# A change to a kernel

A Trainium2 kernel in Tile. Each change is traced through the code before it is run; then its result is given, and at the end why.

## The inputs

From the reference program:

~~~python
D_MODEL = 1024
BATCH = 1
SEQ = 512
DEPTH = 1
DEC_BATCH = 1
DEC_SEQ = 1024
PAST_LEN = 128
HEAD_DIM = 64
N_Q_HEADS = 8
N_KV_HEADS = 2
GROUP = N_Q_HEADS // N_KV_HEADS
ATTN_W = N_Q_HEADS * HEAD_DIM
KV_W = N_KV_HEADS * HEAD_DIM
POOL_WINDOWS = (2, 4, 8, 16)
POOL_CH = 128
POOL_W = POOL_CH * len(POOL_WINDOWS)
MIX_W = ATTN_W + POOL_W
IN_W = ATTN_W + 2 * KV_W + POOL_W
D_FF = 4 * D_MODEL
PLE_DIM = 256
GRID_W = 64
ROPE_THETA = 10000.0
ROPE_PAIRS = HEAD_DIM // 4
Q_BLOCK = 128
EPS = 1e-6
kernel_name = "hybrid_gqa_pool_encoder"
_drawn_inputs = setup_inputs
def setup_inputs(seed: int = 0) -> dict:
    key = jax.random.key(seed)
    ks = jax.random.split(key, 20)
    f32 = jnp.float32
    def nrm(k, shape, scale):
        return jax.random.normal(k, shape, f32) * scale
    def gain(k, shape):
        return 1.0 + 0.05 * jax.random.normal(k, shape, f32)
    return {
        "x_prompt": nrm(ks[0], (BATCH, SEQ, D_MODEL), 1.0),
        "x_sample": nrm(ks[1], (DEC_BATCH, DEC_SEQ, D_MODEL), 1.0),
        "p_prompt": nrm(ks[2], (DEPTH, BATCH, SEQ, PLE_DIM), 1.0),
        "p_sample": nrm(ks[3], (DEPTH, DEC_BATCH, DEC_SEQ, PLE_DIM), 1.0),
        "norm_mix_g": gain(ks[4], (DEPTH, D_MODEL)),
        "w_in": nrm(ks[5], (DEPTH, D_MODEL, IN_W), D_MODEL ** -0.5),
        "q_norm_g": gain(ks[6], (DEPTH, HEAD_DIM)),
        "k_norm_g": gain(ks[7], (DEPTH, HEAD_DIM)),
        "w_pool": nrm(ks[8], (DEPTH, len(POOL_WINDOWS), POOL_CH, POOL_CH), POOL_CH ** -0.5),
        "pool_scale": gain(ks[9], (DEPTH, POOL_W)),
        "w_out": nrm(ks[10], (DEPTH, MIX_W, D_MODEL), MIX_W ** -0.5),
        "norm_mlp_g": gain(ks[11], (DEPTH, D_MODEL)),
        "w_up": nrm(ks[12], (DEPTH, D_MODEL, D_FF), D_MODEL ** -0.5),
        "w_down": nrm(ks[13], (DEPTH, D_FF, D_MODEL), D_FF ** -0.5),
        "norm_ple_g": gain(ks[14], (DEPTH, D_MODEL)),
        "w_ple_gate": nrm(ks[15], (DEPTH, D_MODEL, D_MODEL), D_MODEL ** -0.5),
        "w_ple_proj": nrm(ks[16], (DEPTH, PLE_DIM, D_MODEL), PLE_DIM ** -0.5),
        "final_norm_g": gain(ks[17], (D_MODEL,)),
    }
def setup_inputs(seed=0):
    import zlib
    import numpy as np
    out = dict(_drawn_inputs(seed))
    spreads = {}
    factors = {'q_norm_g': 8.0, 'k_norm_g': 8.0, 'norm_ple_g': 24.969}
    for name, (base, spread) in spreads.items():
        noise = np.random.default_rng([zlib.crc32(name.encode()), seed]).standard_normal(out[name].shape)
        drawn = base * np.exp(spread * noise) if base else spread * noise
        out[name] = __import__('jax').numpy.asarray(drawn.astype(out[name].dtype))
    for name, factor in factors.items():
        out[name] = (out[name] * factor).astype(out[name].dtype)
    return out
~~~

## The kernel

This version passes the check below. Parts that the changes do not touch are left out, as marked.

~~~python
import math
from collections import deque
from contextlib import ExitStack
import concourse.bass as bass
import concourse.tile as tile
from concourse import mybir
from concourse._compat import with_exitstack
F32 = mybir.dt.float32
F32R = mybir.dt.float32r
AF = mybir.ActivationFunctionType
ALU = mybir.AluOpType
AX = mybir.AxisListType
PSUM = bass.MemoryType.PSUM
DRAM = bass.MemoryType.DRAM
NOSYNC = mybir.DependencyInfo(mybir.DependencyClass.NoSync, mybir.DependencyReason.DATA)
P = 128
D = 1024
KD = D // P
EPS = 1e-6
NQ, NKV, HD = 8, 2, 64
NH = NQ + NKV
WINDOWS = (2, 4, 8, 16)
PAD = 8
SEQS = ((0, 8), (8, 4))
NT = 12
NF = 32
CH = 512
# ... lines 28 to 35 stand in the diff
    class pe:
        @staticmethod
        def matmul(*a, **k):
            last_pe[0] = nc.tensor.matmul(*a, **k).ins
        @staticmethod
        def transpose(*a, **k):
            last_pe[0] = nc.tensor.transpose(*a, **k).ins
    def load(dst, src):
        ins = sy.dma_start(dst, src).ins
        if last_pe[0] is not None:
# ... lines 46 to 51 stand in the diff
    dram = ctx.enter_context(tc.tile_pool(name="dram", bufs=1, space=DRAM))
    pst = ctx.enter_context(tc.tile_pool(name="pst", bufs=2, space=PSUM))
    eng = mybir.EngineType
    ctx.enter_context(tc.manual_schedule(engines={eng.PE, eng.Activation, eng.DVE, eng.Pool}))
    def slot(shape, dt, name):
        n = math.prod(shape[1:])
        full = slots.tile([P, SLOT], dt, tag="s", name=name)
        v = full[:, 0:n]
        if len(shape) == 3:
            v = v.rearrange("p (a b) -> p a b", a=shape[1])
        elif len(shape) == 4:
            v = v.rearrange("p (a b c) -> p a b c", a=shape[1], b=shape[2])
        return v
    def tp_ps(name):
        return pst.tile([P, CH], F32, tag="tp", name=name)
    def psum_tags(**tags):
        pool = tc.alloc_tile_pool(name="ps_" + "_".join(tags), bufs=1, space=PSUM, reuse_waits="tile")
        def get(tag, name):
            return pool.tile([P, tags[tag][0] * CH], F32, tag=tag, name=name, bufs=tags[tag][1])
        return get, pool.release
    mhalf = const.tile([P, NH], F32, name="mhalf")
    gp.memset(mhalf, -0.5)
    def rstd_of(ss, eps, name, n=1):
        r = small.tile([P, NH], F32, tag="rstd", name=name, bufs=6)
        gp.tensor_scalar(r[:, :n], ss[:, :n], eps, None, op0=ALU.add)
        gp.tensor_tensor(r[:, :n], r[:, :n], mhalf[:, :n], op=ALU.pow)
        return r
# ... lines 79 to 85 stand in the diff
        raw = slot([P, KD, P], F32, f"xt{t}")
        for part in parts:
            load(raw[:, part], xT[t][:, part])
        return raw
    def split_x(t, raw, part=slice(0, KD)):
        if part.start == 0:
            xt[t] = [slot([P, KD, P], F32R, f"x{t}_{i}") for i in range(2)]
        hi, lo = (x[:, part] for x in xt[t])
        sc.copy(hi, raw[:, part])
        ve.tensor_tensor(lo, raw[:, part], as32(hi), op=ALU.subtract)
    def load_xn(t):
        nat = slot([P, D], F32, f"xn{t}")
        load(nat, xn[t * P:(t + 1) * P, :])
        return nat
    def stat_x(t, nat):
        ss = small.tile([P, 1], F32, tag="ss", name=f"ssx{t}")
        sc.activation(nat, nat, AF.Square, scale=1.0 / math.sqrt(D), accum_out=ss)
        rx[t] = rstd_of(ss, EPS, f"rx{t}")
    rx = {}
    w2raw = {}
    gmix_sb = const.tile([P, KD], F32, name="gmix_sb")
    def load_w(k):
        raw = slot([P, D], F32, f"w1r{k}")
        load(raw, w1[k])
        if k % 2 == 0:
            w2raw[k // 2] = slot([P, 2, 256], F32, f"w2r{k}")
            load(w2raw[k // 2], w2[k // 2])
            w2t = slot([P, 2, 2, 256], F32R, f"w2_{k}")
            W2[k], W2[k + 1] = [[w2t[:, b, i] for i in range(2)] for b in range(2)]
        W1[k] = [slot([P, D], F32R, f"w1_{k}_{i}") for i in range(2)]
        return raw, w2raw[k // 2][:, k % 2]
    def split_w(k, raws):
        g = gmix_sb[:, k:k + 1]
        for r, W in zip(raws, (W1[k], W2[k])):
            sc.activation(W[0], r, AF.Copy, scale=g)
            ve.scalar_tensor_tensor(W[1], r, g, as32(W[0]), op0=ALU.mult, op1=ALU.subtract)
    load(gmix_sb, g_mix)
    head, tail = slice(0, 2), slice(2, KD)
    x0 = load_x(0, (head,))
    raws = [load_w(0)]
    load(x0[:, tail], xT[0][:, tail])
# ... lines 127 to 131 left out
    for k in range(1, KD):
        if k + 1 < KD:
            raws.append(load_w(k + 1))
        split_w(k, raws[k])
        if k == 1:
            split_x(1, x1)
    n0, n1 = load_xn(0), load_xn(1)
    x2, n2 = load_x(2), load_xn(2)
    stat_x(0, n0)
    stat_x(1, n1)
    id_sb = const.tile([P, P], F32, name="id_sb")
# ... lines 143 to 148 stand in the diff
    load(edge_sb, edge)
    csr = slot([P, 2, 8, 32], F32, "csr")
    load(csr, cs)
    tab = {}
    for nm, g in (("q", q_g), ("k", k_g)):
        graw = small.tile([P, HD], F32, tag="graw", name=f"g{nm}", bufs=2)
        load(graw, g)
        if nm == "k":
            gp.tensor_scalar(graw, graw, 8.0, None, op0=ALU.mult)
        tb = slot([P, 2, 8, HD], F32, f"tab{nm}")
        for i in range(2):
            gp.tensor_tensor(
                tb[:, i].rearrange("p a (b c) -> p a b c", b=2),
                graw.rearrange("p (b c) -> p b c", b=2).unsqueeze(1).to_broadcast([P, 8, 2, 32]),
                csr[:, i].unsqueeze(2).to_broadcast([P, 8, 2, 32]), op=ALU.mult)
            tab[nm, i] = tb[:, i]
    def transpose4(dst, src):
        for i in range(4):
            pe.transpose(dst[:, i * P:(i + 1) * P], src[:, i * P:(i + 1) * P], id_sb)
    zs = {}
    def mm_k(t, k):
        if k == 0:
            zs[t] = ps("z", f"z{t}")
        z = zs[t]
        for i, (x_, w_) in enumerate(((0, 0), (0, 1), (1, 0))):
            st, sp = (k == 0 and i == 0), (k == KD - 1 and i == 2)
            x = xt[t][x_][:, k, :]
            pe.matmul(z[:, 0:512], x, W1[k][w_][:, 0:512], start=st, stop=sp)
            pe.matmul(z[:, 512:1024], x, W1[k][w_][:, 512:1024], start=st, stop=sp)
            pe.matmul(z[:, 1024:1280], x, W2[k][w_], start=st, stop=sp)
    ks, vs, uT = {}, {}, {}
    def start_chunk(c):
        ks[c] = [slot([P, NKV, CH], F32R, f"ks{c}_{i}") for i in range(2)]
        vs[c] = slot([P, 4, NKV, P], F32R, f"vs{c}")
    def start_u(c):
        two = [slot([P, 2, CH + 2 * PAD], F32, f"uT{c}{i}") for i in range(2)]
        uT[c] = two
        for i in range(2):
            if c != 1:
                gp.memset(two[i][:, :, 0:PAD], 0.0)
            if c != 0:
                gp.memset(two[i][:, :, PAD + CH:], 0.0)
    ev = {}
    def evac(t, s):
        j = t - SEQS[s][0]
        c, b = t // 4, t % 4
        z = zs.pop(t)
        xt.pop(t)
        r = rx.pop(t)[:, 0:1]
        s1 = slot([P, D], F32, f"ea{t}")
# ... lines 199 to 209 left out
        ve.tensor_tensor(a, qz, qz, op=ALU.mult)
        hs = small.tile([P, NH], F32, tag="hs", name=f"hs{t}", bufs=2)
        ve.tensor_reduce(hs, a, axis=AX.X, op=ALU.add)
# ... lines 213 to 216 left out
        ve.tensor_tensor(qz, qz, hr.unsqueeze(2).to_broadcast([P, NH, HD]), op=ALU.mult)
        for dst, i in ((a, 0), (qz, 1)):
# ... lines 219 to 228 left out
    def turn_u(t):
# ... lines 230 to 232 left out
        up = tp_ps(f"up{t}")
# ... lines 234 to 243 left out
    def turn_qk(t):
        c, b = t // 4, t % 4
        _, qd, kd, _ = ev.pop(t)
# ... lines 247 to 253 left out
        for e in range(2):
            h0, l0 = (0, HD) if e == 0 else (HD, 0)
            sc.copy(qs[h0:h0 + HD, :, e, :], qpv[h0:h0 + HD])
            ve.tensor_tensor(qs[l0:l0 + HD, :, e, :], qpv[h0:h0 + HD], as32(qs[h0:h0 + HD, :, e, :]),
                             op=ALU.subtract)
        sy.dma_start(qs_d[t], as32(qs).rearrange("p i e t -> p (i e t)"))
        kpv = kp[:, 0:NKV * P].rearrange("p (g t) -> p g t", g=NKV)
        kh, kl = ks[c]
        sc.copy(kh[:, :, b * P:(b + 1) * P], kpv)
        ve.tensor_tensor(kl[:, :, b * P:(b + 1) * P], kpv, as32(kh[:, :, b * P:(b + 1) * P]), op=ALU.subtract)
    wpt = slot([P, 2, 4 * P], F32R, "wp")
    wp = [wpt[:, i].rearrange("p (a b) -> p a b", a=4) for i in range(2)]
    wpr = slot([P, 4, P], F32, "wpr")
    load(wpr, w_pool)
    sc.copy(wp[0], wpr)
    gp.tensor_tensor(wp[1], wpr, as32(wp[0]), op=ALU.subtract)
    def pool_window(c, g):
        w, W_ = WINDOWS[g], CH + 2 * PAD
        src = uT[c][g // 2][:, g % 2]
        ab = slot([P, 2, W_], F32, f"win{c}{g}")
        cur, oth = ab[:, 0], ab[:, 1]
        lo, hi, h = 1, W_, 1
        gp.tensor_tensor(cur[:, lo:hi], src[:, lo - 1:hi - 1], src[:, lo:hi], op=ALU.add)
        yield
        while 2 * h < w:
            lo, hi = lo + h, hi - h
            gp.tensor_tensor(oth[:, lo:hi], cur[:, lo - h:hi - h], cur[:, lo + h:hi + h], op=ALU.add)
            cur, oth, h = oth, cur, 2 * h
            yield
        for at, e, here in ((PAD, 0, c != 1), (PAD + CH - h, PAD, c != 0)):
            if here:
                gp.tensor_tensor(cur[:, at:at + h], cur[:, at:at + h], edge_sb[:, g, e:e + h], op=ALU.mult)
        dd = cur[:, PAD:PAD + CH]
        gp.tensor_scalar(dd, dd, 1.0 / w, 1.0, op0=ALU.mult, op1=ALU.mult)
        yield
        gp.tensor_tensor(dd, dd, src[:, PAD:PAD + CH], op=ALU.subtract)
        yield
        dhl = slot([P, 2, CH], F32R, f"dhl{c}{g}")
        gp.tensor_scalar(dhl[:, 0], dd, 1.0, 1.0, op0=ALU.mult, op1=ALU.mult)
        yield
        gp.tensor_tensor(dhl[:, 1], dd, as32(dhl[:, 0]), op=ALU.subtract)
        products.append((c, g, dhl))
    products, windows = [], deque()
    def pool_step():
        while windows:
            try:
                return next(windows[0])
            except StopIteration:
                windows.popleft()
                return
    def pool_product(c, g, dhl):
        py = tp_ps(f"py{c}{g}")
        for i, (w_, d_) in enumerate(three([w[:, g, :] for w in wp], [dhl[:, 0], dhl[:, 1]])):
            pe.matmul(py, w_, d_, start=i == 0, stop=i == 2)
# ... lines 308 to 324 stand in the diff
        mm_k(0, k)
        mm_k(1, k - 1)
    evac(0, 0)
    mm_k(1, KD - 1)
    evac(1, 0)
    split_x(2, x2)
    stat_x(2, n2)
    nxt = load_x(3), load_xn(3)
    rotary(0)
    for t in range(2, NT):
        if t % 4 == 0:
            start_chunk(t // 4)
        for k in range(KD):
# ... lines 338 to 345 left out
            if k == 2 and t + 1 < NT:
                split_x(t + 1, nxt[0])
                stat_x(t + 1, nxt[1])
                if t + 2 < NT:
# ... lines 350 to 354 left out
            if k == 2 and t in (5, 8):
                windows.extend(pool_window(t // 4 - 1, g) for g in range(4))
            if k == 4 and products:
                pool_product(*products.pop(0))
            if k > 1:
                pool_step()
            if t == NT - 1 and k == 5:
# ... lines 362 to 364 left out
    ps, ps_free = psum_tags(s=(2, 2), acc=(1, 2))
    fill = deque()
    WO = {}
    hT = {}
    def load_wo(k):
        WO[k] = slot([P, D], F32, f"wor{k}")
        load(WO[k], w_out[k * P:(k + 1) * P, :])
    def split_wo(k):
        raw, WO[k] = WO[k], [slot([P, D], F32R, f"wo{k}_{i}") for i in range(2)]
        sc.copy(WO[k][0], raw)
        gp.tensor_tensor(WO[k][1], raw, as32(WO[k][0]), op=ALU.subtract)
    class Unit:
# ... lines 377 to 385 left out
        def score(self, j):
            hq, nch = self.g * 4 + j, self.nc
            S = ps("s", f"S{self.id}{j}")
            for c in range(nch):
                for i in range(2):
                    pe.matmul(S[:, c * CH:(c + 1) * CH], qsb[self.t][:, hq, :], ks[self.t0 // 4 + c][i][:, self.g, :],
                              start=i == 0, stop=i == 1)
            nm = small.tile([P, 1], F32, tag="nm", name=f"nm{self.id}{j}")
            ve.tensor_reduce(nm, S[:, :nch * CH], axis=AX.X, op=ALU.max, negate=True)
            self.S[j] = S, nm
        def soften(self, j):
            S, nm = self.S.pop(j)
            for c in range(self.nc):
                if j % 2 == 0:
                    self.pr[j // 2, c] = slot([P, 2, CH], F32, f"pr{self.id}{j}{c}")
                sc.activation(self.pr[j // 2, c][:, j % 2], S[:, c * CH:(c + 1) * CH], AF.Exp, bias=nm,
                              accum_out=self.sums[:, j, c:c + 1])
        def norm(self, j):
            rr = small.tile([P, 1], F32, tag="rr", name=f"rr{self.id}{j}")
            if self.nc == 2:
                ve.tensor_tensor(rr, self.sums[:, j, 0:1], self.sums[:, j, 1:2], op=ALU.add)
                ve.reciprocal(rr, rr)
            else:
                ve.reciprocal(rr, self.sums[:, j, 0:1])
            for c in range(self.nc):
                p = self.pr[j // 2, c][:, j % 2]
                gp.tensor_scalar(p, p, rr, 1.0, op0=ALU.mult, op1=ALU.mult)
        def turn(self, kt):
            tp = tp_ps(f"tp{self.id}{kt}")
            c, b = kt // 4, kt % 4
            for j in range(4):
                pe.transpose(tp[:, j * P:(j + 1) * P], self.pr[j // 2, c][:, j % 2, b * P:(b + 1) * P], id_sb)
            self.pt[kt] = tp
        def split(self, kt):
            tp, self.pt[kt] = self.pt[kt], slot([P, 2, CH], F32R, f"pt{self.id}{kt}")
            sc.copy(self.pt[kt][:, 0], tp)
            ve.tensor_tensor(self.pt[kt][:, 1], tp, as32(self.pt[kt][:, 0]), op=ALU.subtract)
        def weigh(self, kt):
            if kt == 0:
                self.o = ps("acc", f"o{self.id}")
            v = vs[self.t0 // 4 + kt // 4][:, kt % 4, self.g, :]
            pt = self.pt.pop(kt)
# ... lines 428 to 430 left out
        def finish(self):
            g, o = self.g, self.o
            ob = slot([P, D], F32, f"ob{self.id}")
            oc = ob[:, 512:768].rearrange("p (i t) -> p i t", i=2)
            sc.copy(ob[0:HD, 0:512], o[HD:P])
            ov = o.rearrange("p (i e t) -> p i e t", i=2, e=2)
            obv = ob[:, 0:512].rearrange("p (i e t) -> p i e t", i=2, e=2)
            for e in range(2):
# ... lines 439 to 483 stand in the diff
    def load_k():
        ks[2] = [slot([P, NKV, CH], F32R, f"ksr{i}") for i in range(2)]
        for d_, x in zip(kv_d, ks[2]):
            load(flat(x), d_)
    def load_v():
        vs[2] = slot([P, 4, NKV, P], F32R, "vsr")
        load(flat(vs[2]), kv_d[2])
    def product():
        pool_product(*products.pop(0))
# ... lines 493 to 500 stand in the diff
        if j == 0:
# ... lines 502 to 511 stand in the diff
        if last:
            last[0].soften(last[1])
        fresh = turning.pop(0) if turning else []
        if cur:
            cur.score(j)
        if last:
            last[0].norm(last[1])
# ... lines 519 to 525 stand in the diff
            un_.turn(kt)
        for un_, kt in fresh:
# ... lines 528 to 581 stand in the diff
            raw = slot([P, D], F32, f"w{nm}r{f}")
            load(raw, src)
            W.append(raw)
        WM[f] = W
    def split_mlp(f):
        for i, nm in enumerate("ud"):
            raw = WM[f][i]
            hl = [slot([P, D], F32R, f"w{nm}{i}_{f}") for i in range(2)]
            sc.copy(hl[0], raw)
            gp.tensor_tensor(hl[1], raw, as32(hl[0]), op=ALU.subtract)
            WM[f][i] = hl
    def up(f, c):
        pu = tp_ps(f"pu{f}{c}")
        for k in range(KD):
            sl = slice(k * P, (k + 1) * P)
            for i, (w_, m_) in enumerate(three([w[:, sl] for w in WM[f][0]], [mt(c, 0, k), mt(c, 1, k)])):
                pe.matmul(pu, w_, m_, start=k == 0 and i == 0, stop=k == KD - 1 and i == 2)
        a = small.tile([P, CH], F32, tag="ra", name=f"ra{f}{c}", bufs=1)
        r = slot([P, 2, CH], F32R, f"r{f}{c}")
        sc.activation(a, pu, AF.Relu)
        sc.activation(r[:, 0], a, AF.Square)
        gp.tensor_tensor(a, a, a, op=ALU.mult)
        rr_[f, c] = r
# ... lines 605 to 746 stand in the diff
    x = np.concatenate([f["x_sample"][0], f["x_prompt"][0]], 0)
    p = np.concatenate([f["p_sample"][0, 0], f["p_prompt"][0, 0]], 0)
    def tiles_T(a):
        return a.reshape(NT, P, a.shape[1] // P, P).transpose(0, 3, 2, 1)
    perm = np.concatenate([np.arange(0, 16), np.arange(32, 48), np.arange(16, 32), np.arange(48, 64)])
    w = f["w_in"][0]
    cols = np.concatenate([h_ * HD + perm for h_ in range(NH)] + [np.arange(NH * HD, 1280)])
    w = w[:, cols].reshape(KD, P, 1280)
    def rows(g):
        return np.broadcast_to(g, (P, g.shape[-1]))
    pos = np.arange(1024)
    inv = np.float32(10000.0) ** (-np.arange(16, dtype=np.float32) / np.float32(16))
    ang = np.concatenate([(pos // 64).astype(np.float32)[:, None] * inv,
                          (pos % 64).astype(np.float32)[:, None] * inv], 1)
    cs = np.stack([np.cos(ang), np.sin(ang)]).astype(np.float32)
    cs = cs.reshape(2, 8, P, 32).transpose(2, 0, 1, 3)
    edge = np.ones((4, 2 * PAD), np.float32)
    for g, win in enumerate(WINDOWS):
        half = win // 2
        for i in range(half):
            edge[g, i] = np.float32(win) / np.float32(i + half)
# ... lines 768 to 781 stand in the diff
    }
def kernel(**inputs):
    import numpy as _np
    import concourse.bacc as _bacc
    import concourse.tile as _tile
    from concourse import mybir as _mybir
    from concourse.bass_utils import run_bass_kernel_spmd as _run
    nc = _bacc.Bacc("TRN2", target_bir_lowering=False, num_devices=1)
    arrays, args = {}, []
    for name, a in _layout(inputs).items():
        a = _np.ascontiguousarray(a)
        arrays[f"in_{name}_dram"] = a
        args.append(nc.dram_tensor(f"in_{name}_dram", a.shape, _mybir.dt.from_np(a.dtype), kind="ExternalInput").ap())
    for i, (shape, dtype) in enumerate(_OUTS):
        dt = _mybir.dt.from_np(_np.dtype(dtype))
        args.append(nc.dram_tensor(f"out_{i}_dram", shape, dt, kind="ExternalOutput").ap())
# ... lines 798 to 801 stand in the diff
~~~

## The check

Each version is built for the chip and then run in the instruction-level simulator with its race detector on. The run must end, and the outputs must be finite and agree with the reference within bounds. A version can fail by a data race, a semaphore race, a deadlock, NaN or inf, wrong values, a read of memory that it has not written, or a refusal by the build. The simulator fills memory that was never written with NaN and refuses most reads of bytes that still belong to an earlier tile. Tile gives a tile its slot at its first write; tiles of one tag take their slots in the order in which the code first writes them, while other ready work may be reordered; a deadlock over slots is found when the kernel is built.

## Change 1, to the kernel above

~~~diff
--- before.py
+++ after.py
@@ -28,8 +28,8 @@
 SLOT = 2 * (CH + 2 * PAD)
 NSLOT = 49
 @with_exitstack
-def encoder_layer(ctx, tc, xT, xn, pT, w1, w2, w_pool, w_out, w_up, w_down, w_gate, w_proj,
-                  g_mix, g_ple, g_mlp, g_fin, q_g, k_g, p_scale, cs, edge, ident, y_prompt, y_sample):
+def encoder_layer(ctx, tc, xT, xn, xr, pT, w1, w2, w_pool, w_out, w_up, w_down, w_gate, w_proj,
+                  g_mix, g_ple, g_mlp, g_fin, q_g, k_g, p_scale, cs, edge, ident, y_out):
     nc = tc.nc
     last_pe = [None]
     ve, sc, gp, sy = nc.vector, nc.scalar, nc.gpsimd, nc.sync
@@ -46,6 +46,8 @@
             tc.add_manual_dep(ins, last_pe[0].name, NOSYNC, reason="not before its turn")
     def as32(ap):
         return ap.bitcast(F32)
+    def flat(ap):
+        return as32(ap).rearrange("p a b -> p (a b)" if len(ap.shape) == 3 else "p a b c -> p (a b c)")
     const = ctx.enter_context(tc.tile_pool(name="const", bufs=1))
     small = ctx.enter_context(tc.tile_pool(name="small", bufs=4))
     slots = ctx.enter_context(tc.tile_pool(name="slots", bufs=NSLOT))
@@ -79,7 +81,7 @@
     def three(a, b):
         return ((a[0], b[0]), (a[0], b[1]), (a[1], b[0]))
     qs_d = [dram.tile([P, NQ * P], F32, name=f"qs_d{t}") for t in range(NT)]
-    yT_d = [[dram.tile([P, 4, CH], F32, name=f"yT_d{c}_{i}") for i in range(2)] for c in range(3)]
+    yT_d = [[dram.tile([P, D], F32, name=f"yT_d{c}_{g}") for g in range(4)] for c in range(3)]
     ps, ps_free = psum_tags(z=(3, 2))
     xt, W1, W2 = {}, {}, {}
     def load_x(t, parts=(slice(0, KD),)):
@@ -143,6 +145,15 @@
     load(id_sb, ident)
     gple_sb = const.tile([P, KD], F32, name="gple_sb")
     load(gple_sb, g_ple)
+    gmlp_sb = const.tile([P, KD], F32, name="gmlp_sb")
+    load(gmlp_sb, g_mlp)
+    gfin_sb = const.tile([P, KD], F32, name="gfin_sb")
+    load(gfin_sb, g_fin)
+    mean_sb = const.tile([P, 1], F32, name="mean_sb")
+    gp.memset(mean_sb, 1.0 / D)
+    ones_sb = const.tile([P, P], F32R, name="ones_sb")
+    gp.memset(as32(ones_sb), 1.0)
+    gp.tensor_scalar(ones_sb, as32(ones_sb), 1.0, 1.0, op0=ALU.mult, op1=ALU.mult)
     psc_sb = const.tile([P, 4], F32, name="psc_sb")
     load(psc_sb, p_scale)
     edge_sb = const.tile([P, 4, 2 * PAD], F32, name="edge_sb")
@@ -308,17 +319,11 @@
         y = slot([P, 2, CH], F32R, f"y{c}{g}")
         sc.activation(y[:, 0], py, AF.Copy, scale=psc_sb[:, g:g + 1])
         ve.scalar_tensor_tensor(y[:, 1], py, psc_sb[:, g:g + 1], as32(y[:, 0]), op0=ALU.mult, op1=ALU.subtract)
-        for i in range(2):
-            sy.dma_start(yT_d[c][i][:, g, :], as32(y[:, i]))
-    cat, qsb = {}, {}
+        sy.dma_start(yT_d[c][g], flat(y))
+    qsb = {}
     def load_q(t):
         qsb[t] = slot([P, NQ, P], F32R, f"qb{t}")
         load(as32(qsb[t]).rearrange("p h t -> p (h t)"), qs_d[t])
-    def load_cat(t):
-        cat[t] = [slot([P, KD, P], F32R, f"cat{t}_{i}") for i in range(2)]
-        b = t % 4
-        for i in range(2):
-            load(as32(cat[t][i][:, 4:8, :]), yT_d[t // 4][i][:, :, b * P:(b + 1) * P])
     start_chunk(0)
     mm_k(0, 0)
     for k in range(1, KD):
@@ -439,45 +444,98 @@
                 ve.tensor_tensor(oc[e * HD:(e + 1) * HD], ov[0:HD, :, e, :], obv[0:HD, :, e, :], op=ALU.add)
             self.oc = oc
         def join(self):
-            g, oc = self.g, self.oc
-            ch, cl = (x[:, 2 * g:2 * g + 2, :] for x in cat[self.t])
+            g, oc, (p, b) = self.g, self.oc, divmod(self.t, 2)
+            if p not in cat:
+                cat[p] = [slot([P, 4, 2 * P], F32R, f"cat{p}_{i}") for i in range(2)]
+            ch, cl = (x[:, 2 * g:2 * g + 2, b * P:(b + 1) * P] for x in cat[p])
             sc.copy(ch, oc)
             gp.tensor_tensor(cl, oc, as32(ch), op=ALU.subtract)
-            if g == NKV - 1:
-                fill.extend(out_proj(self.t))
-    rm, later = {}, []
-    def stat_h(t, nm):
-        junk = slot([P, D], F32, f"jk{nm}{t}")
-        ss = small.tile([P, 1], F32, tag="ss", name=f"ss{nm}{t}")
-        sc.activation(junk, hT[t], AF.Square, scale=1.0 / math.sqrt(D), accum_out=ss)
-        r = small.tile([P, 1], F32, tag="r" + nm, name=f"r{nm}{t}", bufs=NT)
-        gp.tensor_scalar(r, ss, EPS, None, op0=ALU.add)
-        gp.tensor_tensor(r, r, mhalf[:, 0:1], op=ALU.pow)
-        return r
-    def out_proj(t):
+            if g == NKV - 1 and b == 1:
+                fill.extend(heads_out(p))
+    cat, yb = {}, {}
+    chores = deque()
+    def step(n=1):
+        while n and chores:
+            try:
+                next(chores[0])
+                n -= 1
+            except StopIteration:
+                chores.popleft()
+    def rsqrt_rows(parts, w, dst, name):
+        n = w // P
+        ss = tp_ps(f"ss{name}")
+        for b in range(n):
+            for i, part in enumerate(parts):
+                pe.matmul(ss[:, b:b + 1], part[:, b * P:(b + 1) * P], mean_sb, start=i == 0, stop=i == len(parts) - 1)
+        r = small.tile([P, 4], F32, tag="rs", name=f"rs{name}", bufs=2)
+        ve.tensor_scalar(r[:, :n], ss[:, :n], EPS, None, op0=ALU.add)
+        gp.tensor_tensor(r[:, :n], r[:, :n], mhalf[:, :n], op=ALU.pow)
+        rh = small.tile([P, 2, 4], F32R, tag="rh", name=f"rh{name}", bufs=2)
+        gp.tensor_scalar(rh[:, 0, :n], r[:, :n], 1.0, 1.0, op0=ALU.mult, op1=ALU.mult)
+        gp.tensor_tensor(rh[:, 1, :n], r[:, :n], as32(rh[:, 0, :n]), op=ALU.subtract)
+        dg = slot([P, 2, w], F32R, f"dg{name}")
+        for i, e in ((0, gp), (1, ve)):
+            e.tensor_tensor(dg[:, i].rearrange("p (a b) -> p a b", a=n), id_sb.unsqueeze(1).to_broadcast([P, n, P]),
+                            as32(rh[:, i, :n]).unsqueeze(2).to_broadcast([P, n, P]), op=ALU.mult)
+        yield
+        bc = tp_ps(f"bc{name}")
+        for i in range(2):
+            pe.matmul(bc[:, :w], ones_sb, dg[:, i], start=i == 0, stop=i == 1)
+        sc.copy(dst, bc[:, :w])
+        yield
+    bcs = {}
+    def stat(c, nm):
+        acc = slot([P, 2, CH], F32, f"sq{nm}{c}")
+        sc.activation(acc, hT[c][0], AF.Square)
+        yield
+        for a in range(1, 4):
+            sq = slot([P, 2, CH], F32, f"sq{nm}{c}{a}")
+            sc.activation(sq, hT[c][a], AF.Square)
+            ve.tensor_tensor(acc, acc, sq, op=ALU.add)
+            yield
+        yield from rsqrt_rows([acc[:, 0], acc[:, 1]], CH, acc[:, 1], f"{nm}{c}")
+        bcs[nm, c] = acc[:, 1]
+    def load_pool(c):
+        yb[c] = [slot([P, 2, CH], F32R, f"yb{c}{g}") for g in range(4)]
+        for g in range(4):
+            load(flat(yb[c][g]), yT_d[c][g])
+    def load_h(c, a):
+        hT.setdefault(c, {})[a] = slot([P, 2, CH], F32, f"h{c}{a}")
+        load(hT[c][a], xr[c, a])
+    def pool_out(c):
         st = {}
-        def piece(half, q):
+        def piece(d, q):
             def go():
-                sl = slice(half * CH, (half + 1) * CH)
-                if half == 0 and q == 0:
-                    hT[t] = slot([P, D], F32, f"h{t}")
-                    load(hT[t], xn[t * P:(t + 1) * P, :])
+                h = hT[c][d // 2][:, d % 2]
                 if q == 0:
-                    st[half] = ps("acc", f"po{t}{half}")
-                for k in ((4, 5), (6, 7), (0, 1), (2, 3))[q]:
-                    for i, (x_, w_) in enumerate(three([c[:, k, :] for c in cat[t]], [w[:, sl] for w in WO[k]])):
-                        pe.matmul(st[half], x_, w_, start=k == 4 and i == 0, stop=k == 3 and i == 2)
-                if q == 3:
-                    ve.tensor_tensor(hT[t][:, sl], st[half], hT[t][:, sl], op=ALU.add)
-                    if half == 1:
-                        later.append(lambda: rm.__setitem__(t, stat_h(t, "m")))
+                    st[d] = ps("acc", f"pp{c}{d}")
+                    if d % 2 == 0 and d < KD - 2:
+                        load_h(c, d // 2 + 1)
+                for g in (2 * q, 2 * q + 1):
+                    ws = [w[:, d * P:(d + 1) * P] for w in WO[4 + g]]
+                    for i, (w_, y_) in enumerate(three(ws, [yb[c][g][:, 0], yb[c][g][:, 1]])):
+                        pe.matmul(st[d], w_, y_, start=g == 0 and i == 0, stop=g == 3 and i == 2)
+                if q == 1:
+                    ve.tensor_tensor(h, st[d], h, op=ALU.add)
             return go
-        return [piece(half, q) for half in range(2) for q in range(4)]
+        return [piece(d, q) for d in range(KD) for q in range(2)]
+    def heads_out(p):
+        c, sl = p // 2, slice(p % 2 * 2 * P, (p % 2 + 1) * 2 * P)
+        def piece(d):
+            def go():
+                h = hT[c][d // 2][:, d % 2, sl]
+                po = ps("acc", f"po{p}{d}")[:, 0:2 * P]
+                for k in range(4):
+                    ws = [w[:, d * P:(d + 1) * P] for w in WO[k]]
+                    for i, (w_, x_) in enumerate(three(ws, [x[:, k, :] for x in cat[p]])):
+                        pe.matmul(po, w_, x_, start=k == 0 and i == 0, stop=k == 3 and i == 2)
+                ve.tensor_tensor(h, po, h, op=ALU.add)
+                if d == KD - 1 and p % 2:
+                    chores.append(stat(c, "m"))
+            return go
+        return [piece(d) for d in range(KD)]
     units = [(s, t, g) for s in range(2) for t in range(SEQS[s][0], sum(SEQS[s])) for g in range(NKV)]
-    load_cat(0)
     kv_d = [dram.tile([P, D], F32, name=f"kv_d{i}") for i in range(3)]
-    def flat(ap):
-        return as32(ap).rearrange("p a b -> p (a b)" if len(ap.shape) == 3 else "p a b c -> p (a b c)")
     def store_kv():
         for d_, x in zip(kv_d, (*ks.pop(2), vs.pop(2))):
             sy.dma_start(d_, flat(x))
@@ -493,8 +551,21 @@
     first_prompt = 4 * NKV * SEQS[0][1]
     extras = {1: (lambda: turn_u(NT - 1),), 3: (lambda: rotary(NT - 1),), 8: (lambda: turn_qk(NT - 1), store_kv),
               first_prompt - 2: (load_k,), first_prompt: (load_v,)}
-    wo_order = (4, 5, 6, 7, 0, 1, 2, 3)
+    for k in range(4, 8):
+        load_wo(k)
+    load_pool(0)
+    load_h(0, 0)
+    def also(*acts):
+        return lambda: [act() for act in acts]
+    wo_in = [also(lambda: [load_wo(k) for k in range(4)])] + [lambda k=k: split_wo(k) for k in range(4)]
+    wo_back = [also(lambda: [load_wo(k) for k in range(4, 8)], lambda: load_pool(2), lambda: load_h(2, 0))]
+    wo_back += [lambda k=k: split_wo(k) for k in range(4, 8)]
+    pool1 = pool_out(1)
+    pool0 = pool_out(0)
+    pool0[12] = also(pool0[12], lambda: load_pool(1), lambda: load_h(1, 0))
+    fill.extend(pool0 + pool1 + wo_in)
     windows.extend(pool_window(2, g) for g in range(4))
+    WO_BACK, WO_SPLIT = 68, {0: 4, 1: 5, 2: 6, 3: 7}
     turning, lag, last, done = [], [], None, []
     for at in range(4 * len(units) + 6):
         idx, j = divmod(at, 4)
@@ -502,10 +573,9 @@
             cur = Unit(*units[idx]) if idx < len(units) else None
             if cur and cur.g == 0 and cur.t + 1 < NT:
                 load_q(cur.t + 1)
-        if cur and cur.g == 0 and j == 2:
-            load_cat(cur.t)
-        if at < 16 and at % 2 == 0:
-            load_wo(wo_order[at // 2])
+        if at == WO_BACK:
+            fill.extend(wo_back)
+            fill.extend(pool_out(2))
         for un_ in done:
             un_.finish()
         joining = done
@@ -519,7 +589,7 @@
             if last[1] == 3:
                 n = last[0].n
                 turning += [[(last[0], kt) for kt in range(i * n // 4, (i + 1) * n // 4)] for i in range(4)]
-        filled = bool(fill)
+        filled = bool(fill) and at >= 4
         if filled:
             done = [un_ for un_, kt in lag if un_.weigh(kt)]
         for un_, kt in fresh:
@@ -528,54 +598,40 @@
             un_.split(kt)
         for un_ in joining:
             un_.join()
-        for go in later:
-            go()
-        later.clear()
         if not filled:
             done = [un_ for un_, kt in lag if un_.weigh(kt)]
-        for _ in range(1 if cur else 2):
-            if fill:
-                fill.popleft()()
+        if at >= 4:
+            for _ in range(1 if cur else 2):
+                if fill:
+                    fill.popleft()()
         lag = fresh
         last = (cur, j) if cur else None
         for go in extras.get(at, ()):
             go()
-        if 2 <= at < 18 and at % 2 == 0:
-            split_wo(wo_order[at // 2 - 1])
+        if at in WO_SPLIT:
+            split_wo(WO_SPLIT[at])
         if at > 3:
             if products:
                 pool_product(*products.pop(0))
             pool_step()
+            step()
     for un_ in done:
         un_.finish()
         un_.join()
-    mT, WM, rr_, ms = {}, {}, {}, {}
-    gm = slot([P, D], F32, "gm")
-    load(gm, g_mlp)
+    mT, WM, rr_ = {}, {}, {}
     def mt(c, i, k):
         return mT[c, i, k // 2][:, k % 2, :]
-    def prep_m(t, on_pool=False):
-        m = ms[t] = slot([P, D], F32, f"mn{t}")
-        if on_pool:
-            gp.tensor_scalar(m, hT[t], rm[t], 1.0, op0=ALU.mult, op1=ALU.mult)
-            gp.tensor_tensor(m, m, gm, op=ALU.mult)
-        else:
-            ve.scalar_tensor_tensor(m, hT[t], rm[t], gm, op0=ALU.mult, op1=ALU.mult)
-    def prep_turn(t):
-        c, b = t // 4, t % 4
-        if b == 0:
+    def prep(c):
+        for a in range(4):
+            m = slot([P, 2, CH], F32, f"mn{c}{a}")
+            for e in range(2):
+                ve.scalar_tensor_tensor(m[:, e], hT[c][a][:, e], gmlp_sb[:, 2 * a + e:2 * a + e + 1], bcs["m", c],
+                                        op0=ALU.mult, op1=ALU.mult)
             for i in range(2):
-                for a in range(4):
-                    mT[c, i, a] = slot([P, 2, CH], F32R, f"m{c}_{i}_{a}")
-        m = ms.pop(t)
-        for q in range(2):
-            tp = tp_ps(f"mt{t}{q}")
-            transpose4(tp, m[:, q * CH:(q + 1) * CH])
-            tpv = tp.rearrange("p (a k t) -> p a k t", a=2, k=2)
-            for a in range(2):
-                hi, lo = (mT[c, i, 2 * q + a][:, :, b * P:(b + 1) * P] for i in range(2))
-                sc.copy(hi, tpv[:, a])
-                ve.tensor_tensor(lo, tpv[:, a], as32(hi), op=ALU.subtract)
+                mT[c, i, a] = slot([P, 2, CH], F32R, f"m{c}_{i}_{a}")
+            sc.copy(mT[c, 0, a], m)
+            gp.tensor_tensor(mT[c, 1, a], m, as32(mT[c, 0, a]), op=ALU.subtract)
+            yield
     def load_mlp(f):
         W = []
         for nm, src in (("u", w_up[f]), ("d", w_down[f * P:(f + 1) * P, :])):
@@ -605,142 +661,166 @@
         low.append(lambda: ve.tensor_tensor(r[:, 1], a, as32(r[:, 0]), op=ALU.subtract))
     def down(f, c):
         r = rr_.pop((f, c))
-        for b in range(4):
-            t = c * 4 + b
-            pd = ps("d", f"pd{f}{t}")
-            bs = slice(b * P, (b + 1) * P)
-            for i, (x_, w_) in enumerate(three([r[:, 0, bs], r[:, 1, bs]], WM[f][1])):
-                for half in range(2):
-                    sl = slice(half * CH, (half + 1) * CH)
-                    pe.matmul(pd[:, sl], x_, w_[:, sl], start=i == 0, stop=i == 2)
-            ve.tensor_tensor(hT[t], pd, hT[t], op=ALU.add)
-            if b == 1 and low:
+        for a in range(4):
+            pd = ps("d", f"pd{f}{c}{a}")
+            for e in range(2):
+                d = 2 * a + e
+                ws = [w[:, d * P:(d + 1) * P] for w in WM[f][1]]
+                for i, (w_, x_) in enumerate(three(ws, [r[:, 0], r[:, 1]])):
+                    pe.matmul(pd[:, e * CH:(e + 1) * CH], w_, x_, start=i == 0, stop=i == 2)
+            ve.tensor_tensor(hT[c][a], pd.rearrange("p (a b) -> p a b", a=2), hT[c][a], op=ALU.add)
+            if a == 1 and low:
                 low.popleft()()
     low = deque()
-    EARLY = 5
-    for i in range(100):
-        if not fill and i >= 3 * EARLY:
-            break
-        if i % 3 == 0 and i // 3 < EARLY:
-            prep_m(i // 3)
-        if i % 3 == 2 and i // 3 < EARLY:
-            prep_turn(i // 3)
-        if i == 4:
-            load_mlp(0)
-        if i == 9:
+    load_mlp(0)
+    chores.append(prep(0))
+    at = 0
+    while fill:
+        fill.popleft()()
+        step()
+        if at == 3:
             split_mlp(0)
-        if i == 10:
+        if at == 4:
             load_mlp(1)
-        for go in later:
-            go()
-        later.clear()
-        if fill:
-            fill.popleft()()
-    for go in later:
-        go()
+        at += 1
     ps_free()
     ps, ps_free = psum_tags(d=(2, 3))
     split_mlp(1)
-    turns = deque(range(EARLY, NT))
-    prep_m(EARLY, True)
-    def prep_next():
-        if turns:
-            t = turns.popleft()
-            if t + 1 < NT:
-                prep_m(t + 1, True)
-            prep_turn(t)
+    chores.extend(prep(c) for c in (1, 2))
     for c in range(3):
-        for step in (up, down):
+        while (c, 1, 3) not in mT:
+            step()
+        for what in (up, down):
             for f in range(2):
-                step(f, c)
+                what(f, c)
                 if low:
                     low.popleft()()
-                prep_next()
+                step(3)
         if c == 1:
             load_mlp(2)
     split_mlp(2)
+    WG, WP, gin = {}, {}, {}
+    def load_g(k):
+        WG[k] = slot([P, D], F32, f"wgr{k}")
+        load(WG[k], w_gate[k * P:(k + 1) * P, :])
+    def split_g(k):
+        raw, WG[k] = WG[k], [slot([P, D], F32R, f"wg{k}_{i}") for i in range(2)]
+        g = gple_sb[:, k:k + 1]
+        sc.activation(WG[k][0], raw, AF.Copy, scale=g)
+        ve.scalar_tensor_tensor(WG[k][1], raw, g, as32(WG[k][0]), op0=ALU.mult, op1=ALU.subtract)
+    def load_p(k):
+        WP[k] = slot([P, D], F32, f"wpr{k}")
+        load(WP[k], w_proj[k * P:(k + 1) * P, :])
+    def split_p(k):
+        raw, WP[k] = WP[k], [slot([P, D], F32R, f"wpj{k}_{i}") for i in range(2)]
+        sc.copy(WP[k][0], raw)
+        gp.tensor_tensor(WP[k][1], raw, as32(WP[k][0]), op=ALU.subtract)
+    def load_pp(c):
+        gin[c, "r"] = slot([P, 2, CH], F32, f"pr{c}")
+        load(gin[c, "r"], pT[c])
+    def gate_in(c, e):
+        raw = gin.pop((c, "r"))
+        hl = gin[c, "h"] = []
+        pp = gin[c, "p"] = [slot([P, 2, CH], F32R, f"pp{c}_{i}") for i in range(2)]
+        sc.copy(pp[0], raw)
+        gp.tensor_tensor(pp[1], raw, as32(pp[0]), op=ALU.subtract)
+        yield
+        for a in range(4):
+            hl.append([slot([P, 2, CH], F32R, f"hg{c}{a}_{i}") for i in range(2)])
+            sc.copy(hl[a][0], hT[c][a])
+            e.tensor_tensor(hl[a][1], hT[c][a], as32(hl[a][0]), op=ALU.subtract)
+            yield
     order = [(f, c) for f in range(2, NF) for c in range(3)]
     for i, (f, c) in enumerate(order):
         up(f, c)
-        if c == 0 and f + 1 < NF:
-            load_mlp(f + 1)
-        elif c == 1 and f + 1 < NF:
-            split_mlp(f + 1)
+        if f + 1 < NF:
+            if c == 0:
+                load_mlp(f + 1)
+            elif c == 1:
+                split_mlp(f + 1)
+        elif c == 0:
+            load_p(0), load_p(1), load_g(0), load_g(1)
+        elif c == 1:
+            load_g(2), load_g(3), load_g(4), load_g(5), load_pp(0)
+        else:
+            load_g(6), load_g(7)
+            step(2)
         if i:
             down(*order[i - 1])
         elif low:
             low.popleft()()
+        if f == NF - 1:
+            if c == 0:
+                split_p(0), split_p(1), split_g(0), split_g(1)
+            elif c == 1:
+                split_g(2), split_g(3), split_g(4), split_g(5)
+                chores.extend((gate_in(0, gp), stat(0, "g")))
+            else:
+                split_g(6), split_g(7)
+                step(3)
     down(*order[-1])
     ps_free()
     ps, ps_free = psum_tags(g=(1, 6))
-    WG, WP = [], []
-    for k in range(KD):
-        raw = slot([P, D], F32, f"wgr{k}")
-        load(raw, w_gate[k * P:(k + 1) * P, :])
-        WG.append([slot([P, D], F32R, f"wg{k}_{i}") for i in range(2)])
-        g = gple_sb[:, k:k + 1]
-        sc.activation(WG[k][0], raw, AF.Copy, scale=g)
-        ve.scalar_tensor_tensor(WG[k][1], raw, g, as32(WG[k][0]), op0=ALU.mult, op1=ALU.subtract)
-    for k in range(2):
-        raw = slot([P, D], F32, f"wpr{k}")
-        load(raw, w_proj[k * P:(k + 1) * P, :])
-        WP.append([slot([P, D], F32R, f"wpj{k}_{i}") for i in range(2)])
-        sc.copy(WP[k][0], raw)
-        gp.tensor_tensor(WP[k][1], raw, as32(WP[k][0]), op=ALU.subtract)
-    gf = slot([P, D], F32, "gf")
-    load(gf, g_fin)
-    gt = {}
-    def gate_in(t):
-        pp = slot([P, 4, 2, P], F32R, f"pp{t}")
-        raw = slot([P, 2, P], F32, f"pr{t}")
-        load(raw, pT[t])
-        sc.copy(pp[:, 0], raw)
-        gp.tensor_tensor(pp[:, 1], raw, as32(pp[:, 0]), op=ALU.subtract)
-        junk = slot([P, D], F32, f"jk{t}")
-        ss = small.tile([P, 1], F32, tag="ss", name=f"ssg{t}")
-        sc.activation(junk, hT[t], AF.Square, scale=1.0 / math.sqrt(D), accum_out=ss)
-        r = rstd_of(ss, EPS, f"rg{t}")
-        hl = [slot([P, D], F32R, f"hg{t}_{i}") for i in range(2)]
-        for q in range(2):
-            tp = tp_ps(f"ht{t}{q}")
-            sl = slice(q * CH, (q + 1) * CH)
-            transpose4(tp, hT[t][:, sl])
-            sc.copy(hl[0][:, sl], tp)
-            ve.tensor_tensor(hl[1][:, sl], tp, as32(hl[0][:, sl]), op=ALU.subtract)
-        gt[t] = (pp, r, hl, junk)
-    def gate(t):
-        pp, r, hl, sig = gt.pop(t)
-        ss = small.tile([P, 2], F32, tag="ssf", name=f"ssf{t}")
-        sq = slot([P, D], F32, f"sq{t}")
-        for half in range(2):
-            sl = slice(half * CH, (half + 1) * CH)
-            pj = ps("g", f"pj{t}{half}")
-            for k in range(2):
-                for i, (x_, w_) in enumerate(three([pp[:, a, k, :] for a in range(2)], [w[:, sl] for w in WP[k]])):
-                    pe.matmul(pj, x_, w_, start=k == 0 and i == 0, stop=k == 1 and i == 2)
-            pg = ps("g", f"pg{t}{half}")
-            for k in range(KD):
-                ksl = slice(k * P, (k + 1) * P)
-                for i, (x_, w_) in enumerate(three([x[:, ksl] for x in hl], [w[:, sl] for w in WG[k]])):
-                    pe.matmul(pg, x_, w_, start=k == 0 and i == 0, stop=k == KD - 1 and i == 2)
-            if half == 0 and t + 1 < NT:
-                gate_in(t + 1)
-            sc.activation(sig[:, sl], pg, AF.Sigmoid, scale=r[:, 0:1])
-            ve.tensor_tensor(sig[:, sl], pj, sig[:, sl], op=ALU.mult)
-            ve.tensor_tensor(hT[t][:, sl], hT[t][:, sl], sig[:, sl], op=ALU.add)
-            sc.activation(sq[:, sl], hT[t][:, sl], AF.Square, scale=1.0 / math.sqrt(D), accum_out=ss[:, half:half + 1])
-        gp.tensor_tensor(ss[:, 0:1], ss[:, 0:1], ss[:, 1:2], op=ALU.add)
-        r3 = rstd_of(ss, EPS, f"rf{t}")
-        dst, b = (y_sample, t) if t < 8 else (y_prompt, t - 8)
-        for half in range(2):
-            sl = slice(half * CH, (half + 1) * CH)
-            ve.scalar_tensor_tensor(hT[t][:, sl], hT[t][:, sl], r3[:, 0:1], gf[:, sl], op0=ALU.mult, op1=ALU.mult)
-            sy.dma_start(dst[0, b * P:(b + 1) * P, sl], hT[t][:, sl])
-    gate_in(0)
-    for t in range(NT):
-        gate(t)
+    def gate(c, o, w, d, sq):
+        cols, tok = slice(d * P, (d + 1) * P), slice(o, o + w)
+        a, e = divmod(d, 2)
+        pj = ps("g", f"pj{c}{o}{d}")[:, :w]
+        for k in range(2):
+            ws = [x[:, cols] for x in WP[k]]
+            for i, (w_, x_) in enumerate(three(ws, [x[:, k, tok] for x in gin[c, "p"]])):
+                pe.matmul(pj, w_, x_, start=k == 0 and i == 0, stop=k == 1 and i == 2)
+        pg = ps("g", f"pg{c}{o}{d}")[:, :w]
+        for k in range(KD):
+            ws = [x[:, cols] for x in WG[k]]
+            for i, (w_, x_) in enumerate(three(ws, [x[:, k % 2, tok] for x in gin[c, "h"][k // 2]])):
+                pe.matmul(pg, w_, x_, start=k == 0 and i == 0, stop=k == KD - 1 and i == 2)
+        if d == 0:
+            while ("g", c) not in bcs:
+                step()
+        if d == KD - 1 and c < 2 and o == 0:
+            for _ in gate_in(c + 1, ve):
+                pass
+        s = slot([P, w], F32, f"s{c}{o}{d}")
+        h = hT[c][a][:, e, tok]
+        ve.tensor_tensor(s, pg, bcs["g", c][:, tok], op=ALU.mult)
+        sc.activation(s, s, AF.Sigmoid)
+        ve.tensor_tensor(s, pj, s, op=ALU.mult)
+        ve.tensor_tensor(h, h, s, op=ALU.add)
+        sc.activation(s, h, AF.Square)
+        if d == 0:
+            sq.append(s)
+        elif d < KD - 1:
+            gp.tensor_tensor(sq[0], sq[0], s, op=ALU.add)
+        else:
+            sq.append(s)
+    def finish(c, o, w, sq):
+        tok = slice(o, o + w)
+        r = slot([P, w], F32, f"fr{c}{o}")
+        yield from rsqrt_rows(sq, w, r, f"f{c}{o}")
+        for a in range(4):
+            for e in range(2):
+                h = hT[c][a][:, e, tok]
+                ve.scalar_tensor_tensor(h, h, gfin_sb[:, 2 * a + e:2 * a + e + 1], r, op0=ALU.mult, op1=ALU.mult)
+            sy.dma_start(y_out[c, a][:, :, tok], hT[c][a][:, :, tok])
+            yield
+    groups = ((0, 0, CH), (1, 0, CH), (2, 0, CH // 2), (2, CH // 2, CH // 2))
+    for c, o, w in groups:
+        sq = []
+        for d in range(KD):
+            if d == 6 and c < 2:
+                load_pp(c + 1)
+            gate(c, o, w, d, sq)
+            if d == 1 and c < 2:
+                chores.append(stat(c + 1, "g"))
+            step(2)
+        chores.append(finish(c, o, w, sq))
+    while chores:
+        step()
     ps_free()
-_OUTS = [((1, 512, 1024), "float32"), ((1, 1024, 1024), "float32")]
+_OUTS = [((3, 4, P, 2, CH), "float32")]
+def _unlayout(y):
+    y = y.transpose(0, 4, 1, 3, 2).reshape(1, NT * P, D)
+    return y[:, 1024:], y[:, :1024]
 def _layout(inputs):
     import numpy as np
     f = {k: np.asarray(v) for k, v in inputs.items()}
@@ -768,14 +848,15 @@
             edge[g, PAD + i] = np.float32(win) / np.float32(win - i)
     edge = np.broadcast_to(edge, (P, 4, 2 * PAD))
     return {
-        "xT": tiles_T(x), "xn": x, "pT": tiles_T(p),
+        "xT": tiles_T(x), "xn": x, "xr": x.reshape(3, CH, 4, 2, P).transpose(0, 2, 4, 3, 1),
+        "pT": p.reshape(3, CH, 2, P).transpose(0, 3, 2, 1),
         "w1": w[:, :, :1024], "w2": w[:, :, 1024:].reshape(4, 2, P, 256).transpose(0, 2, 1, 3),
         "w_pool": f["w_pool"][0].transpose(1, 0, 2),
         "w_out": f["w_out"][0],
         "w_up": f["w_up"][0].reshape(KD, P, NF, P).transpose(2, 1, 0, 3).reshape(NF, P, D),
         "w_down": f["w_down"][0], "w_gate": f["w_ple_gate"][0], "w_proj": f["w_ple_proj"][0],
         "g_mix": f["norm_mix_g"][0].reshape(KD, P).T, "g_ple": f["norm_ple_g"][0].reshape(KD, P).T,
-        "g_mlp": rows(f["norm_mlp_g"][0]), "g_fin": rows(f["final_norm_g"]),
+        "g_mlp": f["norm_mlp_g"][0].reshape(KD, P).T, "g_fin": f["final_norm_g"].reshape(KD, P).T,
         "q_g": rows(f["q_norm_g"][0][perm]), "k_g": rows(f["k_norm_g"][0][perm]),
         "p_scale": f["pool_scale"][0].reshape(4, P).T,
         "cs": cs, "edge": edge, "ident": np.eye(P, dtype=np.float32),
@@ -798,4 +879,4 @@
     with _tile.TileContext(nc) as tc:
         encoder_layer(tc, *args)
     r = _run(nc, [arrays], core_ids=[0])
-    return tuple(r.results[0][f"out_{i}_dram"] for i in range(len(_OUTS)))
+    return _unlayout(r.results[0]["out_0_dram"])
~~~

### Trace

1. The diff in order.
- Signature: `xr`, `y_out` added.
- `flat` moves up.
- `yT_d` becomes one [P, D] DRAM tile per (c, g).
- Constants added: `gmlp_sb`, `gfin_sb`, `mean_sb`, `ones_sb`.
- `pool_product` stores one tile, and `load_cat` goes.
- `join` fills `cat[p]` for a pair of token tiles.
- `chores`, `step`, `rsqrt_rows`, `stat`, `load_pool`, `load_h`, `pool_out` and `heads_out` replace `out_proj`; the residual becomes feature-major `hT[c][a]`.
- The attention loop's fill schedule and the WO loads change.
- `prep` replaces the turned preparation; `down`, the last MLP trip, `gate`, `finish` and the layouts are rewritten.

2. Layout. `xr` is (3, 4, 128, 2, 512), so `hT[c][a][p, e, tok]` is feature (2a+e)·128+p. `gmlp_sb[:, 2*a+e]` and `gfin_sb` have that index. `pT` is (3, 128, 2, 512), matching `gin[c,"r"]` and WP's rows. `_unlayout` goes to (c, tok, a, e, p) and returns prompt, then sample, the original order. Closed.

3. `rsqrt_rows`. Do the column groups in `ss` spoil each other, since each has `start=i == 0` in one bank? The Trainium skill's PSUM page says a starting matmul clears bits over the bank, not data. Column b is complete before b+1 starts, so nothing still accumulates. The sum is over two halves and 128 partitions, times 1/1024: the mean square. `dg[p, a*128+b] = id[p,b]*rh[p,a]`, and the ones matmul gives rstd of token a·128+b on all partitions. `ve` and `sc` read PSUM; `gp` sees only SBUF. `dst` is `acc[:, 1]`, already read by the `ss` matmuls, a tracked dependence.

4. Pool outputs. Is every `yT_d` written before `load_pool`? Windows take 5, 6, 7, 8 calls, 26 per chunk. Chunk 0 starts at t=5, k=2, six calls a tile: 24 by t=8, the last at t=9 k=3, product at k=4. Chunk 1 gets 16 calls by t=11, the remaining 10 at `at`=4..13, last product at 14. `load_pool(1)` hangs on `pool0[12]`, run at `at`=16. Chunk 2 ends near 40; its load is at 68. All writes come first in code.

5. `hT` loads. `load_h(0,0)` is before the loop; d=0, 2, 4 load a=1, 2, 3, used from d=2, 4, 6. Chunk 1's a=0 comes at piece 12 of pool0, chunk 2's in `wo_back`. The names exist before each lookup.

6. WO. Raw 4..7 are loaded before the loop and split at `at`=0..3; pieces start at 4. pool0 runs 4..19, pool1 20..35, `wo_in` 36..40. A pair p joins last at 16p+22 (22, 38, 54, 70, 86, tail), so heads0 runs 41..48, heads1 49..56, heads2 57..64. At 68 come `wo_back` (68..72) and pool2 (73..88), then heads3 from 89. Each `heads_out` follows the `pool_out` of its chunk and a split WO[0..3].

7. PSUM tag `acc` has two banks. A unit's `o` lives from its weigh of kt 0 to `finish` at the head of the next iteration; the next unit weighs later. One pool piece pair holds the other bank; a head piece opens and closes its own. Two suffice. `tp`: two turns are split before `step` writes `ss` or `bc`, each evacuated in its own step.

8. Slots, the main risk: 49, and a tile takes one at first write in code order. `pr` for sample units peaks at 6 (old four, new two; c=0 dies at 4n+6). At 18: WO 8, yb 8, hT 5, ks/vs 6, cat 2, uT 2, window and dhl 2, wp 1, qsb 2, pr 6, pt 2, ob 1 = 45. At 35: WO 8, yb 4, hT 8, cat 4, ks/vs 6, uT 1, window 1, wp 1, qsb 2, pr 6, pt 2 = 43. At 87: WO 16, yb 4, hT 12, cat 4, ks/vs 3, bcs 1, qsb 2, pr 4, pt 1 = 47. After 88 WO[4..7] and yb die. No count exceeds 49.

9. Slots in the MLP. At c=2 of the first loop: hT 12, mT 24, WM[0] and WM[1] 8, WM[2] raws 2, r 2 = 48. Is prep's `m` alive too? The fill loop ends with prep(0) done and stat(2) begun; c=0 gives 12 steps, so prep(2) ends in the first step of c=1, live 47 there. At f≥2 the peak is about 47. At f=31, each `up(31,c)` kills 8 of mT before the gate weights grow; about 45 at the end.

10. Slots in the gate. Group 0, d=6: weights 20, hT 12, gin 10, two bcs, sq[0], s, raw = 47. `gate_in(1)` comes after the d=7 matmuls that last read gin 0. `finish(0)` then runs in group 1 and `hT[0]` dies.

11. Chore order. Could `prep` or `gate` see a missing `bcs`? `chores` is first-in first-out; stat(2,"m") is appended by the last fill piece, before prep(1) and prep(2). `while (c, 1, 3) not in mT` has prep(c) queued. gate_in(0) and stat(0,"g") are queued after `down(31,0)`, so hT[0] is final; gate at d=0 steps until `("g", c)` exists. stat(c+1) reads a chunk no gate has yet altered.

12. `low`: up(i) appends, down(i-1) pops at a=1, so each low half is emitted before its own `down`. `pd` has two banks, one accumulation group in each. `sq[0]` gathers d=0..6, `sq[1]` is d=7: all eight.

13. SBUF bytes: slots 49·1056·4 = 206,976. Constants padded to 32 B: 1,536. Printed small tags: rstd 384, ss 128, graw 512, hs 128, nm 128, rr 128, ra 2,048, rs 64, rh 64, in all 3,584. Sum 212,096 against about 212,800, leaving about 700 B. `sums` and anything else small is allocated in left-out lines. The net growth is +608 for constants, +128 for rs and rh, less 384 for `rm` and 128 for `ssf`: 224 B. The printed lines fit.

14. Weighing. No missing writer, illegal operand or bank clash turned up. The riskiest access is the first write of late pool and WO tiles near `at`=87, closed by the count of 47 and by `pool_out(2)` ending at 88. The residual risks are slot pressure and the SBUF margin. The forecast is that it builds and agrees with the reference.

Verdict before the run: it passes the check (chance of passing: 81 in 100).

### Result

The version passed the check.

## Why change 1 passed

A near version deadlocked:

~~~text
DeadlockException: Deadlock detected!
Tile s001_13083 (needed by I-13084, InstTensorTensor from kernel.py::782) is waiting for a slot of tag 's' of pool 'slots' (bufs=49); all of that tag's slots are held by h00_1918, h01_2024, h02_2208, h03_2412, h10_2622, h11_2808, h12_2995, h13_3188, h20_5165, h21_5294, h22_5412, h23_5530, hg00_0_12873, hg00_1_12874, hg01_0_12877, hg01_1_12878, hg02_0_12922, hg02_1_12923, hg03_0_12926, hg03_1_12927, hg10_0_13043, hg10_1_13044, hg11_0_13047, hg11_1_13048, pp0_0_12930, pp0_1_12931, pr1_13041, s000_13035, sqg0_13002, wg0_0_12742, wg0_1_12743, wg1_0_12746, wg1_1_12747, wg2_0_12821, wg2_1_12822, wg3 [cut]
[cut]
~~~

From that version to this one (the hunks that bear on the fault; 4 others are left out):

~~~diff
--- before.py
+++ after.py
@@ -718,18 +716,19 @@
         sc.copy(WP[k][0], raw)
         gp.tensor_tensor(WP[k][1], raw, as32(WP[k][0]), op=ALU.subtract)
-    def gate_in(c):
-        raw = slot([P, 2, CH], F32, f"pr{c}")
-        load(raw, pT[c])
+    def load_pp(c):
+        gin[c, "r"] = slot([P, 2, CH], F32, f"pr{c}")
+        load(gin[c, "r"], pT[c])
+    def gate_in(c, e):
+        raw = gin.pop((c, "r"))
         hl = gin[c, "h"] = []
-        for a in range(4):
-            hl.append([slot([P, 2, CH], F32R, f"hg{c}{a}_{i}") for i in range(2)])
-            sc.copy(hl[a][0], hT[c][a])
-            gp.tensor_tensor(hl[a][1], hT[c][a], as32(hl[a][0]), op=ALU.subtract)
-            yield
         pp = gin[c, "p"] = [slot([P, 2, CH], F32R, f"pp{c}_{i}") for i in range(2)]
         sc.copy(pp[0], raw)
         gp.tensor_tensor(pp[1], raw, as32(pp[0]), op=ALU.subtract)
         yield
-        yield from stat(c, "g")
+        for a in range(4):
+            hl.append([slot([P, 2, CH], F32R, f"hg{c}{a}_{i}") for i in range(2)])
+            sc.copy(hl[a][0], hT[c][a])
+            e.tensor_tensor(hl[a][1], hT[c][a], as32(hl[a][0]), op=ALU.subtract)
+            yield
     order = [(f, c) for f in range(2, NF) for c in range(3)]
     for i, (f, c) in enumerate(order):
@@ -776,6 +775,10 @@
             for i, (w_, x_) in enumerate(three(ws, [x[:, k % 2, tok] for x in gin[c, "h"][k // 2]])):
                 pe.matmul(pg, w_, x_, start=k == 0 and i == 0, stop=k == KD - 1 and i == 2)
-        while c not in gated:
-            step()
+        if d == 0:
+            while ("g", c) not in bcs:
+                step()
+        if d == KD - 1 and c < 2 and o == 0:
+            for _ in gate_in(c + 1, ve):
+                pass
         s = slot([P, w], F32, f"s{c}{o}{d}")
         h = hT[c][a][:, e, tok]
@@ -801,16 +804,13 @@
             sy.dma_start(y_out[c, a][:, :, tok], hT[c][a][:, :, tok])
             yield
-    gated = set()
-    def ready(c):
-        gated.add(c)
-        yield
-    chores.append(ready(0))
     groups = ((0, 0, CH), (1, 0, CH), (2, 0, CH // 2), (2, CH // 2, CH // 2))
     for c, o, w in groups:
         sq = []
         for d in range(KD):
+            if d == 6 and c < 2:
+                load_pp(c + 1)
             gate(c, o, w, d, sq)
-            if d == 0 and o == 0 and c < 2:
-                chores.extend((gate_in(c + 1), ready(c + 1)))
+            if d == 1 and c < 2:
+                chores.append(stat(c + 1, "g"))
             step(2)
         chores.append(finish(c, o, w, sq))
~~~

The easiest place to break was the 49-slot pool in the gate phase. In group 0 the slots hold `wg` 16, `wpj` 4, `hT` 12, and `hg0`/`pp0` 10, which the matmuls read until d=7. That is 42, so a second set of ten `hg`/`pp` tiles cannot fit beside it.

The change emits `gate_in(c + 1, ve)` only under `if d == KD - 1 and c < 2 and o == 0`, after the d=7 `pj` and `pg` matmuls. Those are the last readers of the old set, and they need none of the new tiles.

The near version queued `gate_in(c+1)` after `gate(c, o, 0)`, and `step(2)` ran it at once. Its message lists `hT` 12, `hg0` 8, `hg10`/`hg11` 4, `pp0` 2, `pr1`, `s000` and `sqg0`: 29. With 16 `wg` and 4 `wpj` (the list is cut, so the rest is inferred) that makes 49.

`s001`, the next write in `gate`, then has no slot. The d=7 matmuls that would free `hg0` need a bank of tag `g`, six in all, two per d, and from d=1 on those are released only by instructions on `s001` and the `s` tiles after it. The rule is from the message and the code: a tile needs a free slot at its first write.

On a chip. No chip run of this version is shown, and a pass in the simulator leaves that open.

The trace in hindsight. The forecast was right. Step 10 decided it: it placed `gate_in(1)` after the d=7 matmuls that last read the old set and summed 47 slots, which recounts as 20+12+10+2+1+1+1.

Step 14 misplaces one write: by step 6 the late pool and WO tiles are first written from `at`=68 to 72, not near 87, which is only where the count of 47 was taken. The window calls (26 per chunk), the join times 16p+22, the 212,096 bytes and the slot sums 45, 43, 47 and 48 all recount.

The pass settles two doubts for the build: slot pressure at unsampled points, and the margin of about 700 bytes, which rested on left-out lines holding nothing larger. "About 47" and "about 45" in step 9 were estimates.

To carry over. When a change prefetches the next group's tiles into a full slot pool, sum the tiles still to be read or written by later instructions of any engine at the point where the new set is first written, and, if the new set does not fit beside them, check that the old set's last reader is emitted before it.
